# Adaptive-norm hybrid block with mLSTM and gated delta branches and FFN

A Trainium2 kernel in Tile, and a series of changes to it. Each change is traced through the code, then its result is given.

The kernel normalizes and modulates 256 tokens, runs projections for two recurrent branches, merges them through gates, and ends with a gated feed-forward layer and a final norm. Large products go through `fjob` and `tjob`, generators that load weights into `raw` tiles, split them on ScalarE and VectorE into F32R halves `wh` and `wl`, and accumulate three matmuls per block into PSUM tiles of tag `acc`. `tjob` keeps one PSUM tile per 128 tokens with 512 output columns, and `fjob` keeps 128 features by 256 tokens. Callbacks named `done` evacuate the sums, some into DRAM tiles that later stages reload. Tile dependencies and slot counts per tag order the engines, `order` pins chosen instructions to program order, and generators interleave independent work.

## The inputs

The reference program's inputs, by name, type and shape:

~~~text
x: float32 [1, 256, 2048]
c: float32 [1, 2048]
ada_w: float32 [1, 2048, 12288]
ada_b: float32 [1, 12288]
norm_mix_w: float32 [1, 2048]
w_in: float32 [1, 2048, 18512]
mlstm_b_i: float32 [1, 2, 4]
mlstm_b_f: float32 [1, 2, 4]
mlstm_norm_w: float32 [1, 2048]
gdn_conv_w: float32 [1, 5, 6144]
gdn_A_log: float32 [1, 2, 16]
gdn_dt_bias: float32 [1, 2, 16]
gdn_norm_w: float32 [1, 2048]
w_branch_a: float32 [1, 2048, 2048]
w_branch_b: float32 [1, 2048, 2048]
w_out: float32 [1, 2048, 2048]
norm_ffn_w: float32 [1, 2048]
w_gate_up: float32 [1, 2048, 11264]
w_down: float32 [1, 5632, 2048]
norm_final_w: float32 [2048]
~~~

## The kernel

This version passes the check below. Parts that the changes do not touch are left out, as marked.

~~~python
from contextlib import ExitStack
import numpy as np
import concourse.bass as bass
import concourse.tile as tile
from concourse import mybir
from concourse._compat import with_exitstack
F32 = mybir.dt.float32
F32R = mybir.dt.float32r
AF = mybir.ActivationFunctionType
ALU = mybir.AluOpType
PSUM = bass.MemoryType.PSUM
P = 128
T = 256
D = 2048
KB = D // P
EPS = 1e-6
NH_A, DK_A, DV_A = 4, 256, 512
NH_B, DK_B = 16, 128
FF = 5632
FB = FF // P
KD = 11
GRP = 4
N0 = 4 + 3 * GRP
PK_ADAB = 0
PK_NMIX = 96
PK_NFFN = 112
PK_MNW = 128
PK_GNW = 144
PK_CONV = 160
PK_GB = 400
PK_ALOG = 401
PK_N = 402
CS_D = 0
CS_ID = 128
CS_SGN = 384
CS_OWN = 385
CS_NEXT = 389
CS_HALF = 393
CS_EVEN = 395
CS_ODD = 396
CS_N = 397
@with_exitstack
def hybrid_block(ctx: ExitStack, tc: tile.TileContext, xr, nfr, crow, pk_d, cst_d, ada2, ada4, win0, winb, wint, wba, wbb, wo, wgu, wd, out, dbg=None):
    nc = tc.nc
    V, S, G, PE = nc.vector, nc.scalar, nc.gpsimd, nc.tensor
    def pool(stack, name, bufs=1, **kw):
        return stack.enter_context(tc.tile_pool(name=name, bufs=bufs, **kw))
# ... lines 48 to 52 left out
    crp = pool(ctx, "crp")
    bigA = pool(sa, "bigA", 2, side="right")
    def big(p, dt, name):
        return p.tile([P, KB, T], dt, tag="b16", name=name)
    def order(ins, yes=True):
        return tc.keep_in_program_order(ins) if yes else ins
    def gps(name):
        return g_ps.tile([P, 512], F32, tag="g", name=name)
    row_c = crp.tile([P, D + 2], F32, name="crow")
    pk = cp.tile([P, PK_N], F32, name="pk")
    cst = cp.tile([P, CS_N], F32, name="cst")
    cp.tile([P, 20], F32, name="edge")
    c1 = st.tile([1, D], F32, tag="raw", bufs=3, name="c1")
# ... lines 66 to 70 left out
    ones = cp.tile([P, P], F32, name="ones")
    V.memset(ones, 1.0)
    ones1 = ones[:, 0:1]
    epsc = cp.tile([P, 1], F32, name="epsc")
    V.memset(epsc, EPS)
    mod = cp.tile([P, 96], F32, name="mod")
    V.memset(row_c[:, D:], 1.0)
    def c_row(g):
        pc_ = acc_ps.tile([P, 512], F32, tag="acc", name=f"crow{g}")
        order(PE.matmul(pc_, ones[0:1], c1[:, g * 512 : (g + 1) * 512], start=True, stop=True))
        order(S.activation(row_c[:, g * 512 : (g + 1) * 512], pc_, AF.Silu))
    def ada_part(part, row_c):
        c0 = part * KB
        for b in range(KB):
            raw = st.tile([P, D], F32, tag="raw", bufs=3, name=f"ada{part}_{b}")
            nc.sync.dma_start(raw, ada4[part - 2, b])
            V.scalar_tensor_tensor(raw, raw, 1.0, row_c[:, :D], ALU.mult, ALU.mult, accum_out=mod[:, c0 + b : c0 + b + 1])
            yield True
        V.tensor_tensor(mod[:, c0 : c0 + KB], mod[:, c0 : c0 + KB], pk[:, PK_ADAB + c0 : PK_ADAB + c0 + KB], ALU.add)
        yield True
    background = []
    count, every = [0], [0]
    def sums(n=1):
        while n and background:
            if next(background[0], None):
                n -= 1
            else:
                background.pop(0)
    def pump():
        count[0] += 1
        if every[0] and count[0] % every[0] == 0:
            sums()
    def fjob(name, src, done):
        ps = acc_ps.tile([P, 512], F32, tag="acc", name=f"acc_{name}")
        o = ps[:, :T]
        raw = st.tile([P, KB, P], F32, tag="raw", bufs=3, name=f"raw_{name}")
        nc.sync.dma_start(raw, src)
        for k0 in range(0, KB, 8):
            wh = st.tile([P, 8, P], F32R, tag="wh", bufs=3, name=f"wh_{name}_{k0}")
            wl = st.tile([P, 8, P], F32R, tag="wl", bufs=3, name=f"wl_{name}_{k0}")
            S.activation(wh, raw[:, k0 : k0 + 8], AF.Copy)
            V.tensor_tensor(wl, raw[:, k0 : k0 + 8], wh.bitcast(F32), ALU.subtract)
            for k in range(8):
                kk = k0 + k
                PE.matmul(o, wh[:, k], hh[:, kk], start=kk == 0, stop=False)
                PE.matmul(o, wh[:, k], hl[:, kk], start=False, stop=False)
                PE.matmul(o, wl[:, k], hh[:, kk], start=False, stop=kk == KB - 1)
            if k0:
                pump()
                done(o)
            yield True
    def tjob(name, chunks, xh, xl, done, early=0, by_token=None, steps=1):
        raws = {}
        def halves(u, k0):
            if u not in raws:
                raws[u] = st.tile([P, 4, 512], F32, tag="raw", bufs=3, name=f"raw_{name}_{u}")
                nc.sync.dma_start(raws[u], chunks[u])
            wh = st.tile([P, 2, 512], F32R, tag="wh", bufs=3, name=f"wh_{name}_{u}_{k0}")
            wl = st.tile([P, 2, 512], F32R, tag="wl", bufs=3, name=f"wl_{name}_{u}_{k0}")
            order(S.activation(wh, raws[u][:, k0 : k0 + 2], AF.Copy), early)
            order(V.tensor_tensor(wl, raws[u][:, k0 : k0 + 2], wh.bitcast(F32), ALU.subtract), early)
            return wh, wl
        todo = [(u, k0) for u in range(len(chunks)) for k0 in (0, 2)]
        made = []
        for i, q in enumerate(todo[:early]):
            made.append(halves(*q))
            if steps > 1 or i == early - 1:
                yield True
        ps = [acc_ps.tile([P, 512], F32, tag="acc", name=f"acc_{name}_{t}") for t in range(2)]
        last = 4 * len(chunks) - 1
        if by_token:
            todo = todo[:-2]
        for n, (u, k0) in enumerate(todo):
            wh, wl = made.pop(0) if made else halves(u, k0)
            for k in range(2):
                kk = 4 * u + k0 + k
                for t in range(2):
                    c = slice(t * P, (t + 1) * P)
                    order(PE.matmul(ps[t], xh[:, kk, c], wh[:, k], start=kk == 0, stop=False), early and steps > 1)
                    PE.matmul(ps[t], xl[:, kk, c], wh[:, k], start=False, stop=False)
                    PE.matmul(ps[t], xh[:, kk, c], wl[:, k], start=False, stop=kk == last)
            if k0:
                pump()
                if u == len(chunks) - 1:
                    done(ps)
            yield True
            if early and steps > 1:
                if n + early < len(todo):
                    made.append(halves(*todo[n + early]))
                yield True
        if by_token:
            w = [halves(len(chunks) - 1, k0) for k0 in (0, 2)]
            by_token()
            for t in range(2):
                c = slice(t * P, (t + 1) * P)
                for k in range(4):
                    kk = last - 3 + k
                    wh, wl = (a[:, k % 2] for a in w[k // 2])
                    PE.matmul(ps[t], xh[:, kk, c], wh, start=False, stop=False)
                    PE.matmul(ps[t], xl[:, kk, c], wh, start=False, stop=False)
                    PE.matmul(ps[t], xh[:, kk, c], wl, start=False, stop=kk == last)
                done(t, ps[t])
                yield True
    def run(job):
        for _ in job:
            pass
    fills = []
    def fill(n=1):
        while n and fills:
            if next(fills[0], None):
                n -= 1
            else:
                fills.pop(0)
    def split(hi, lo, v):
        S.activation(hi, v, AF.Copy)
        V.tensor_tensor(lo, v, hi.bitcast(F32), ALU.subtract)
    bT = cp.tile([P, 2, 32], F32, name="bT")
    eT = cp.tile([P, 2, 2, 8], F32, name="eT")
    mT = cp.tile([P, 2, 2, 8], F32, name="mT")
# ... lines 190 to 196 left out
    ob_d = [tc.dram_tile([4, P, T], F32, name=f"ob_d{g}") for g in range(4)]
    inst_d = [tc.dram_tile([64, 32, 32], F32, name=f"inst_d{g}") for g in range(NH_B // GRP)]
    inv_d = [tc.dram_tile([32, 4, 16, 32], F32, name=f"inv_d{g}") for g in range(NH_B // GRP)]
    hh = big(bigA, F32R, "hh")
    hl = big(bigA, F32R, "hl")
    evp = pool(sa, "evp", side="right")
    fr = pool(sx, "fr", side="right")
    Dm = cst[:, CS_D : CS_D + 384]
    heads, parts = {}, {}
    npad = [0]
    NB = 6
    NP_ = 4
    pads = []
    for i in range(NP_):
        pd = fr.tile([P, T + 4], F32, name=f"pad{i}")
        G.memset(pd, 0.0)
        pads.append(pd)
    def decay_load(h):
        al = parts[h][2]
        G.memset(al[:, :, 0:8], 0.0)
        G.dma_start(al[:, :, 8:], alpha_d[:, h].partition_broadcast(P))
    def gdn_conv(h, j, ps):
        if j == 0:
            al = fr.tile([P, 2, T + 8], F32, tag="al", bufs=2, name=f"al{h}")
            kq = fr.tile([P, 2, T], F32, tag="kq", bufs=2, name=f"kq{h}")
            vf = fr.tile([P, T], F32, tag="vf", bufs=2, name=f"vf{h}")
            parts[h] = (kq, vf, al)
            if ps is not None:
                decay_load(h)
        kq, vf, al = parts[h]
        cb = (16 + h, h, 32 + h)[j]
        w = [pk[:, PK_CONV + 5 * cb + i : PK_CONV + 5 * cb + i + 1] for i in range(5)]
        pd = pads[npad[0] % NP_]
        npad[0] += 1
        if ps is not None:
            S.activation(pd[:, 2 : T + 2], ps, AF.Copy)
        cv = fr.tile([P, T], F32, tag="cv", bufs=2, name=f"cv{h}_{j}")
        S.activation(cv, pd[:, 2 : T + 2], AF.Copy, scale=w[2])
        for i in (0, 1, 3, 4):
            V.scalar_tensor_tensor(cv, pd[:, i : i + T], w[i], cv, ALU.mult, ALU.add)
        S.activation(kq[:, j] if j < 2 else vf, cv, AF.Silu)
        if ps is None:
            evict(3 * h + j + 1 + NP_)
    szs = {}
    def keep(dst, fn, name):
        def done(ps):
            ev = evp.tile([P, 2, 512], F32, tag="ev", bufs=2, name=f"ev_{name}")
            for t in range(2):
                S.activation(ev[:, t], ps[t], fn)
            S.dma_start(dst, ev)
        return done
    def keep_f(dst, name):
        def done(ps):
            ev = evp.tile([P, T], F32, tag="evf", bufs=2, name=f"ev_{name}")
            S.activation(ev, ps, AF.Copy)
            S.dma_start(dst, ev)
        return done
    def z_job(g, early=0):
        def done(ps):
            szs[g] = evp.tile([P, 2, 512], F32, tag="sz", bufs=1, name=f"sz{g}")
            for t in range(2):
                S.activation(szs[g][:, t], ps[t], AF.Silu)
        return tjob(f"z{g}", [wint[g, u] for u in range(4)], hh, hl, done, early)
    def b_job(h, j):
        return fjob(f"b{h}_{j}", winb[3 * (h - GRP) + j], lambda ps: gdn_conv(h, j, ps))
    def a_qk(h, j):
        return fjob(f"a{h}_{j}", winb[36 + 4 * h + j], keep_f(kq_d[h][j], f"a{h}_{j}"))
    def a_vo(i, h):
        return tjob(
            f"{'vo'[i]}{h}", [wint[4 + 4 * i + h, u] for u in range(4)], hh, hl,
            keep((v_d, o_d)[i][h], (AF.Copy, AF.Sigmoid)[i], f"{'vo'[i]}{h}"),
        )
    def m_job(i, g):
        return tjob(
            f"m{'ab'[i]}{g}", [wint[12 + 4 * i + g, u] for u in range(4)], hh, hl,
            keep((ma_d, mb_d)[i][g], AF.Sigmoid, f"m{'ab'[i]}{g}"),
        )
    rest = [a_vo(0, h) for h in range(NH_A)]
    for i in range(4):
        rest += [m_job(1, i), a_vo(1, i)] + [a_qk(i, j) for j in range(4) if i or j == 3] + [m_job(0, i)]
    def evict(o):
        if o <= 3 * GRP:
            S.activation(pads[(o - 1) % NP_][:, 2 : T + 2], first[o], AF.Copy)
    def gates(w0, zz, first):
# ... lines 281 to 284 left out
        u = w0.tile([P, T], F32, name="u")
        S.activation(u, zz, AF.Abs)
        S.activation(u, u, AF.Exp, scale=-1.0)
        ea = w0.tile([P, 1], F32, name="ea")
        order(S.activation(ea, pk[:, PK_ALOG : PK_ALOG + 1], AF.Exp))
        tr = w0.tile([P, 2, T], F32, name="tr")
# ... lines 291 to 295 left out
        den = w0.tile([P, T], F32, name="gden")
# ... lines 297 to 302 left out
        s2 = w0.tile([P, T], F32, name="s2")
        V.tensor_tensor(s2, u, u, ALU.mult)
        poly = w0.tile([P, T], F32, name="poly")
# ... lines 306 to 314 left out
        sp = w0.tile([P, T], F32, name="sp")
# ... lines 316 to 322 left out
        mm = w0.tile([P, 2, T + 1], F32, name="mm")
        G.memset(mm[64:72], 0.0)
        R = slice(64, 72)
        V.tensor_tensor_scan(mm[R, 0, 1:], fi[R], zz[R], 0.0, ALU.add, ALU.max)
        V.tensor_tensor_scan(mm[R, 1, 0:T][:, ::-1], fi[R, ::-1], zz[R, ::-1], 0.0, ALU.add, ALU.max)
        ex = w0.tile([P, 2, 3, T], F32, name="ex")
        for v, (cur, prev) in enumerate(((mm[R, 0, 1:], mm[R, 0, 0:T]), (mm[R, 1, 0:T], mm[R, 1, 1:]))):
            V.tensor_tensor(ex[R, v, 0], fi[R], prev, ALU.add)
            V.tensor_tensor(ex[R, v, 0], ex[R, v, 0], cur, ALU.subtract)
            V.tensor_scalar(ex[R, v, 1], cur, -1.0, None, ALU.mult)
            V.tensor_tensor(ex[R, v, 2], zz[R], cur, ALU.subtract)
            yield
        S.activation(ex[R], ex[R], AF.Exp)
# ... lines 336 to 342 left out
        ev0 = w0.tile([P, D + 2], F32, tag="ra", bufs=5, name="ev0")
# ... lines 344 to 359 left out
    with ExitStack() as s0:
        w0 = pool(s0, "w0")
        x = w0.tile([P, KB, T], F32, name="x")
        ss = w0.tile([P, 2], F32, name="ssx")
        rows = w0.tile([P, T], F32, name="rows")
        xt = []
        for t in range(2):
            xt.append(w0.tile([P, D + 2], F32, tag="ra", bufs=5, name=f"xt{t}"))
            order(nc.sync.dma_start(xt[t][:, :D], xr[:, t]))
        junk = hl.rearrange("p b t -> p (b t)")
        c_row(0)
        order(S.activation(junk[:, :D], xt[0][:, :D], AF.Square, accum_out=ss[:, 0:1]))
        for g in (1, 2, 3):
            c_row(g)
        order(V.scalar_tensor_tensor(junk[:, D : 2 * D], xt[1][:, :D], 1.0, xt[1][:, :D], ALU.mult, ALU.mult, accum_out=ss[:, 1:2]))
        order(S.activation(ss, ss, AF.Sqrt, bias=epsc, scale=1.0 / D))
        def loads(b):
            ra = [w0.tile([P, D + 2], F32, tag="ra", bufs=5, name=f"ra{b}_{i}") for i in range(2)]
            raw = st.tile([P, N0, P], F32, tag="raw", bufs=3, name=f"raw0_{b}")
            for i in range(2):
                order(nc.sync.dma_start(ra[i], ada2[b, :, i]))
            order(nc.sync.dma_start(raw, win0[b]))
            return ra, raw
        def scale(b, ra):
            m2 = w0.tile([P, 2], F32, tag="m2", bufs=3, name=f"m2_{b}")
            f = pk[:, PK_NMIX + b : PK_NMIX + b + 1]
            order(V.scalar_tensor_tensor(ra[0], ra[0], f, row_c, ALU.mult, ALU.mult, accum_out=m2[:, 0:1]))
            return m2
        def shift(ra, m2):
            order(V.scalar_tensor_tensor(ra[1], ra[1], 1.0, row_c, ALU.mult, ALU.mult, accum_out=m2[:, 1:2]))
# ... lines 390 to 392 left out
        dg = w0.tile([P, T], F32, name="dgx")
        for t in range(2):
            order(V.tensor_scalar(dg[:, t * P : (t + 1) * P], ident, ss[:, t : t + 1], None, ALU.mult))
        shift(ra, m2)
        for b2 in range(KB // 2):
            px = gps(f"pxx{b2}")
            for e in range(2):
# ... lines 400 to 402 left out
        prow = acc_ps.tile([P, 512], F32, tag="acc", name="prow")
        order(PE.matmul(prow[:, :T], ones, dg, start=True, stop=True))
        order(S.activation(rows, prow[:, :T], AF.Copy))
        banks = [acc_ps.tile([P, 512], F32, tag="acc", name=f"first{i}") for i in range(4)]
        banks += [gps(f"first{i}") for i in range(4, 8)]
        first = [banks[o // 2][:, (o % 2) * T : (o % 2 + 1) * T] for o in range(N0)]
        for b in range(KB):
# ... lines 410 to 413 left out
            if b:
                shift(ra, m2)
            order(S.activation(x[:, b], x[:, b], AF.Identity, bias=m2[:, 1:2]))
            order(S.activation(hh[:, b], x[:, b], AF.Copy))
            for bb in ((b - 1,) if b < KB - 1 else (b - 1, b)):
                if bb >= 0:
                    order(V.tensor_tensor(hl[:, bb], x[:, bb], hh[:, bb].bitcast(F32), ALU.subtract))
            for o in range(N0):
                PE.matmul(
                    first[o], raw[:, o], x[:, b], start=b == 0 and o % 2 == 0, stop=b == KB - 1 and o % 2 == 1
                )
        zj = z_job(0, 3)
        next(zj)
        fills[:] = [zj] + rest
        zz = w0.tile([P, T], F32, name="zz")
        for i, _ in enumerate(gates(w0, zz, first)):
            fill(2 if i in (4, 6, 8, 10) else 1)
    bk = pool(sx, "bk")
    own, nxt, half = cst[:, CS_OWN : CS_OWN + 4], cst[:, CS_NEXT : CS_NEXT + 4], cst[:, CS_HALF : CS_HALF + 2]
    even, odd = cst[:, CS_EVEN : CS_EVEN + 1], cst[:, CS_ODD : CS_ODD + 1]
    ccs = [bk.tile([P, 2, 2, P], F32, name=f"cc{i}") for i in range(NB)]
    R = bk.tile([P, 2, 8, 32], F32, name="R")
    X = bk.tile([P, 2, 8, 2, 32], F32, name="X")
    UL = bk.tile([P, 2, 8, P], F32, name="UL")
    for a in ccs + [X, UL]:
        G.memset(a, 0.0)
    uus = {}
    def gdn_phase1(h):
        if h < GRP:
            decay_load(h)
        kq, vf, al = parts.pop(h)
        dec = fr.tile([P, 2, 384], F32, tag="dec", bufs=1, name=f"dec{h}")
# ... lines 446 to 452 left out
        sq = fr.tile([P, 2, T], F32, tag="sqkq", bufs=1, name=f"sqkq{h}")
# ... lines 454 to 462 left out
        sm = bk.tile([P, 12], F32, tag="sm", bufs=NB + 1, name=f"sm{h}")
        r4, sig, nsg = sm[:, 0:4], sm[:, 4:8], sm[:, 8:12]
        nn = fr.tile([P, 8], F32, tag="nn", bufs=2, name=f"nn{h}")
# ... lines 466 to 473 left out
        vv = bk.tile([P, 2, P], F32, tag="vv", bufs=NB, name=f"vv{h}")
        for t in range(2):
            S.activation(vv[:, t], vps[:, t * P : (t + 1) * P], AF.Copy, scale=nn[:, t : t + 1])
        mi = fr.tile([P, 4, P], F32, tag="mi", bufs=1, name=f"mi{h}")
        mb = fr.tile([P, 2, P], F32, tag="mb", bufs=1, name=f"mb{h}")
        gg = bk.tile([P, 2, P], F32, tag="gg", bufs=NB, name=f"gg{h}")
        at = bk.tile([P, 2, 384], F32, tag="at", bufs=NB, name=f"at{h}")
        for t in range(2):
            ks = gps(f"ks{h}_{t}")
            PE.matmul(ks, kq[:, 0, t * P : (t + 1) * P], kq, start=True, stop=True)
            kk, qk = ks[:, 0:T], ks[:, T:]
            dg = kk[:, t * P : (t + 1) * P]
            fdiag = dec[:, 0, 0:P] if t == 0 else dec[:, 0, 256:384]
            bdiag = dec[:, 1, 256:384] if t == 0 else dec[:, 1, P:256]
            V.scalar_tensor_tensor(mi[:, t], dg, ns3[:, t, 0:1], fdiag, ALU.mult, ALU.mult)
            V.scalar_tensor_tensor(mb[:, t], dg, ns3[:, t, 1:2], bdiag, ALU.mult, ALU.mult)
            if t == 0:
                V.tensor_tensor(gg[:, 0], kk[:, P:], dec[:, 0, P:256], ALU.mult)
                V.tensor_tensor(at[:, 0, 0:256], qk, dec[:, 0, 0:256], ALU.mult)
                V.tensor_tensor(at[:, 1, 256:384], qk[:, 0:P], dec[:, 1, 256:384], ALU.mult)
            else:
                V.tensor_tensor(gg[:, 1], kk[:, 0:P], dec[:, 1, 0:P], ALU.mult)
                V.tensor_tensor(at[:, 0, 256:384], qk[:, P:], dec[:, 0, 256:384], ALU.mult)
                V.tensor_tensor(at[:, 1, 0:256], qk, dec[:, 1, 0:256], ALU.mult)
        V.transpose(mi[:, 2:4].rearrange("p t c -> p (t c)"), mb.rearrange("p t c -> p (t c)"))
        g, hl_ = divmod(h, GRP)
        if g not in uus:
            uus[g] = bk.tile([64, 32, 32], F32, tag="uu", bufs=1, name=f"uu{g}")
# ... lines 502 to 515 left out
        yield
    def gdn_invert(g):
        uu = uus.pop(g)
        tmp = bk.tile([64, 256], F32, tag="utmp", bufs=1, name=f"utmp{g}")
        inv = inv_d[g].rearrange("j b (x h) i -> h (b x) j i", h=GRP)
        def store(rows):
            for e in range(GRP):
                G.dma_start(inv[e, :, rows], uu[16 * e : 16 * e + 16, rows])
        yield
        order(V.memset(uu.rearrange("p j i -> p (j i)")[:, ::33], 1.0))
        size = 0
        for i in range(30, 0, -1):
            w = 31 - i
            t3 = tmp[:, 0 : i * w].rearrange("p (j c) -> p j c", j=i)
            order(V.tensor_tensor(
                t3,
                uu[:, 0:i, i : i + 1].broadcast_to([64, i, w]),
                uu[:, i : i + 1, i + 1 :].broadcast_to([64, i, w]),
                ALU.mult,
            ))
            order(V.tensor_tensor(uu[:, 0:i, i + 1 :], uu[:, 0:i, i + 1 :], t3, ALU.add))
            if i == 16:
                store(slice(16, 32))
            size += i * w + 125
            if size > 720:
                size = 0
                yield
        store(slice(0, 16))
    def gdn_blocks(g):
        cg = bk.tile([P, 2, 512], F32, tag="uu", bufs=1, name=f"cg{g}")
        for b in range(4):
            G.dma_start(cg[32 * b : 32 * b + 32, 0], inv_d[g][:, b].rearrange("j x i -> j (x i)"))
        yield
        order(V.transpose(cg[:, 1], cg[:, 0]))
        F_, Bt, Ft, B_ = (cg[:, i // 2, (i % 2) * 256 : (i % 2 + 1) * 256].rearrange("p (m c) -> p m c", m=8) for i in range(4))
        def mix(dst, a, ca, b, cb):
            order(V.tensor_scalar(dst, b, cb, None, ALU.mult))
            order(V.scalar_tensor_tensor(dst, a, ca, dst, ALU.mult, ALU.add))
        mix(R[:, 0], Ft, even, Bt, odd)
        mix(R[:, 1], B_, even, F_, odd)
        yield
        for i, ab in enumerate(((Ft, Bt), (B_, F_))):
            for b in range(4):
                r = slice(32 * b, 32 * b + 32)
                order(S.activation(X[r, i, :, b % 2], ab[b // 2][r], AF.Copy))
            yield
        for i, a in enumerate((F_, B_)):
            for b in range(4):
                r = slice(32 * b, 32 * b + 32)
                order(S.activation(UL[r, i, :, r], a[r], AF.Copy))
            yield
    def gdn_phase2(g, p):
        hd = [heads.pop(4 * g + 2 * p + e) for e in range(2)]
        te = [(t, e) for t in range(2) for e in range(2)]
        hs = slice(2 * p, 2 * p + 2)
        X4 = X.rearrange("p k (t h) q c -> p k t h q c", t=2)
        UL4 = UL.rearrange("p k (t h) c -> p k t h c", t=2)
        m4 = lambda a: a.rearrange("p (t h c) -> p t h c", t=2, h=2)
        p1 = gps(f"p1_{g}_{p}")
        pt0 = bk.tile([P, 4, P], F32, tag="pt", bufs=2, name=f"pt0_{g}_{p}")
        for i, (t, e) in enumerate(te):
            PE.matmul(p1[:, i * 32 : (i + 1) * 32], hd[e][0][:, 0, t], R[:, 0, 4 * t + 2 * p + e], start=True, stop=True)
        V.tensor_tensor(
# ... lines 579 to 583 left out
        p2 = gps(f"p2_{g}_{p}")
        for i, (t, e) in enumerate(te):
            PE.matmul(p2[:, i * 32 : (i + 1) * 32], pt0[:, i], R[:, 1, 4 * t + 2 * p + e], start=True, stop=True)
        E_ = p2[:, 0:P]
        Et = bk.tile([P, P], F32, tag="Et", bufs=1, name=f"Et{g}_{p}")
# ... lines 589 to 595 left out
        pt1 = bk.tile([P, 4, P], F32, tag="pt", bufs=2, name=f"pt1_{g}_{p}")
        for i, (t, e) in enumerate(te):
            PE.matmul(p3[:, i * 64 : (i + 1) * 64], hd[e][0][:, 1, t], X[:, 0, 4 * t + 2 * p + e], start=True, stop=True)
        V.tensor_tensor(
# ... lines 600 to 607 left out
        p4 = gps(f"p4_{g}_{p}")
        for i, (t, e) in enumerate(te):
            PE.matmul(p4[:, i * 64 : (i + 1) * 64], pt1[:, i], X[:, 1, 4 * t + 2 * p + e], start=True, stop=True)
        S.activation(UL4[0:64, 0, :, hs, 64:128], m4(p4[0:64, 0 : 2 * P]), AF.Copy)
        V.tensor_copy(UL4[64:128, 1, :, hs, 0:64], m4(p4[64:128, 0 : 2 * P]))
        yield
        z = bk.tile([P, 2, 4, P], F32, tag="z", bufs=1, name=f"z{g}_{p}")
        r = bk.tile([P, 2, 2, P], F32, tag="r", bufs=1, name=f"r{g}_{p}")
        pair4 = lambda ps: ps.rearrange("p (e k c) -> p e k c", e=2, k=2)
        def apply(name, rhs, t0, t1):
            ps = pair4(gps(f"{name}_{g}_{p}"))
            for e in range(2):
                PE.matmul(ps[:, e, 0], UL4[:, 0, t0, 2 * p + e], rhs(e)[:, 0], start=True, stop=True)
                PE.matmul(ps[:, e, 1], UL4[:, 1, t1, 2 * p + e], rhs(e)[:, 1], start=True, stop=True)
            for e in range(2):
                sg3 = hd[e][5]
                S.activation(z[:, e, t0], ps[:, e, 0], AF.Copy, scale=sg3[:, t0, 0:1])
                S.activation(z[:, e, 2 + t1], ps[:, e, 1], AF.Copy, scale=sg3[:, t1, 1:2])
# ... lines 626 to 652 left out
        for e, on in enumerate(ons):
# ... lines 654 to 656 left out
            obt = bk.tile([P, T], F32, tag="obt", bufs=2, name=f"obt{h}")
# ... lines 658 to 660 left out
    def gdn_norm(g, h, hl_, po, r4):
        on = bk.tile([P, 2, P], F32, tag="on", bufs=2, name=f"on{h}")
        so = bk.tile([P, 6], F32, tag="so", bufs=2, name=f"so{h}")
# ... lines 664 to 676 left out
        return on
    def steps(*gens):
        gens = list(gens)
        while gens:
            gens = [g for g in gens if next(g, "end") != "end"]
            if gens:
                yield
    def drive(gen, n=2):
        for _ in gen:
            fill(n)
    def stream(h0):
        todo = []
        def piece():
            for q in list(todo):
                q[0] -= 1
                if not q[0]:
                    todo.remove(q)
                    next(heads1[q[1]])
# ... lines 695 to 719 left out
    def invert(g):
        gen = gdn_invert(g)
        next(gen)
        fill(4)
        for _ in gen:
            fill(1)
# ... lines 726 to 753 left out
    pool(sc, "edgeC").tile([P, 56], F32, name="edgeC")
# ... lines 755 to 757 left out
    def o_load(g):
        o4 = ml.tile([P, 4, T], F32, tag="o4", bufs=2, name=f"o4_{g}")
        G.dma_start(o4, ob_d[g].rearrange("h p t -> p h t"))
        return o4
    def o_split(g, o4):
        order(S.activation(obh[:, 4 * g : 4 * g + 4], o4, AF.Copy))
        order(V.tensor_tensor(obl[:, 4 * g : 4 * g + 4], o4, obh[:, 4 * g : 4 * g + 4].bitcast(F32), ALU.subtract))
    def mlstm(h):
        kq = ml.tile([P, 4, T], F32, tag="mkq", bufs=2, name=f"mkq{h}")
        G.dma_start(kq, kq_d[h].rearrange("j p t -> p j t"))
        vt = ml.tile([P, 2, DV_A], F32, tag="vt", bufs=2, name=f"vt{h}")
        G.dma_start(vt, v_d[h])
        so = ml.tile([P, 2, DV_A], F32, tag="so", bufs=2, name=f"sgo{h}")
        G.dma_start(so, o_d[h])
        bc = ml.tile([P, 2, T], F32, tag="bc", bufs=2, name=f"bc{h}")
# ... lines 773 to 775 left out
        dec = ml.tile([P, 2, 384], F32, tag="mdec", bufs=2, name=f"mdec{h}")
# ... lines 777 to 810 left out
        dn = ml.tile([P, 2, 2], F32, tag="dn", bufs=2, name=f"dn{h}")
# ... lines 812 to 815 left out
        hs = ml.tile([P, 2, DV_A], F32, tag="hs", bufs=2, name=f"hs{h}")
        sq = ml.tile([P, DV_A], F32, tag="sqh", bufs=2, name=f"sqh{h}")
        ss = ml.tile([P, 2], F32, tag="ssh", bufs=2, name=f"ssh{h}")
# ... lines 819 to 848 left out
    def y_b(g):
        gt = ml.tile([P, 2, 512], F32, tag="gt", bufs=2, name=f"gtb{g}")
        nc.sync.dma_start(gt, mb_d[g])
        def done(ps):
            for t in range(2):
                V.tensor_tensor(mg[:, t, g * 512 : (g + 1) * 512], gt[:, t], ps[t], ALU.mult)
        return tjob(f"yb{g}", [wbb[g, u] for u in range(4)], obh, obl, done)
    def y_a(g, mgh, mgl):
        gt = ml.tile([P, 2, 512], F32, tag="gt", bufs=2, name=f"gta{g}")
        nc.sync.dma_start(gt, ma_d[g])
        def done(ps):
            c = slice(g * 512, (g + 1) * 512)
            for t in range(2):
                V.tensor_tensor(gt[:, t], gt[:, t], ps[t], ALU.mult)
                V.tensor_tensor(mg[:, t, c], mg[:, t, c], gt[:, t], ALU.add)
            for e2 in range(2):
                px = gps(f"pxm{g}_{e2}")
                for e in range(2):
                    f = 2 * e2 + e
                    for t in range(2):
                        PE.transpose(
                            px[:, e * T + t * P : e * T + (t + 1) * P], mg[:, t, g * 512 + f * P : g * 512 + (f + 1) * P], ident
                        )
                b = 4 * g + 2 * e2
                split(mgh[:, b : b + 2], mgl[:, b : b + 2], px.rearrange("p (e t) -> p e t", e=2))
        return tjob(f"ya{g}", [wba[g, u] for u in range(4)], hah, hal, done)
    def y_bs():
        for g in range(4):
            yield from y_b(g)
# ... lines 878 to 893 left out
    pool(sd, "edgeD", side="right").tile([P, 48], F32, name="edgeD")
# ... lines 895 to 897 left out
    mg = mgp.tile([P, 2, D], F32, name="mg")
# ... lines 899 to 917 left out
    x1 = xp.tile([P, 2, D], F32, name="x1")
    S.dma_start(x1, xr)
    def row(part, dst, rp):
        for g in range(4):
            dg = rp.tile([P, 4, P], F32, tag="dg", bufs=2, name=f"dg{part}_{g}")
            for e in range(4):
                c = part * KB + 4 * g + e
                V.tensor_scalar(dg[:, e], ident, mod[:, c : c + 1], None, ALU.mult)
            pr = gps(f"row{part}_{g}")
            PE.matmul(pr, ones, dg.rearrange("p e c -> p (e c)"), start=True, stop=True)
            S.activation(dst[:, g * 512 : (g + 1) * 512], pr, AF.Copy)
    gm = wp.tile([P, D], F32, name="gm")
    row(2, gm, wp)
    def residual(t, g, ps, gate, ss, rp, hold=False):
        c = slice(g * 512, (g + 1) * 512)
        tm = rp.tile([P, 512], F32, tag="tm", bufs=2, name=f"tm{ss.name}_{t}_{g}")
        order(V.tensor_tensor(tm, ps, gate[:, c], ALU.mult), hold)
        order(V.tensor_tensor(x1[:, t, c], x1[:, t, c], tm, ALU.add), hold)
        order(S.activation(tm, x1[:, t, c], AF.Square, accum_out=ss[:, t, g : g + 1]), hold)
    def root():
        order(S.activation(rs1[:, 2:3], ones1, AF.Sqrt))
    def token_rstd(ss, rs, t):
        r = rs[:, t : t + 1]
        order(V.tensor_reduce(r, ss[:, t], mybir.AxisListType.X, ALU.add))
        order(S.activation(r, r, AF.Sqrt, bias=epsc, scale=1.0 / D))
        order(V.reciprocal(r, r))
    ss1 = xp.tile([P, 2, 4], F32, name="ss1")
    rs1 = xp.tile([P, 3], F32, name="rs1")
    sgs, later, xns, hfs = {}, {}, {}, {}
    class Late:
        def __init__(self, key):
            self.key = key
        def __getitem__(self, i):
            return later[self.key][i]
    def gate_done(j):
        def done(ps):
            sgs[j] = later["pool"].tile([P, 2, 512], F32, tag="sg", bufs=2, name=f"sg{j}")
            for t in range(2):
                S.activation(sgs[j][:, t], ps[t], AF.Silu)
        return done
    def gate(j):
        return tjob(f"gt{j}", [wgu[j, 0, u] for u in range(4)], Late("h"), Late("l"), gate_done(j), 0 if j else 2, steps=2)
    gt0 = gate(0)
    affn = xp.tile([P, KB], F32, name="affn")
    for g in range(4):
        def done_o(*a, g=g):
            for t, ps in [a] if g == 3 else enumerate(a[0]):
                residual(t, g, ps, gm, ss1, wp, g == 3)
                if g == 3:
                    token_rstd(ss1, rs1, t)
# ... lines 968 to 983 left out
    pool(ctx, "edgeF").tile([P, 56], F32, name="edgeF")
# ... lines 985 to 987 left out
    hfh = hp.tile([P, KB, T], F32R, name="hfh")
    hfl = hp.tile([P, KB, T], F32R, name="hfl")
    later.update(pool=hp, h=hfh, l=hfl)
    ffh = fp.tile([P, FB, T], F32R, name="ffh")
    ffl = fp.tile([P, FB, T], F32R, name="ffl")
    def normed(q, t, parts, eng):
        if q not in xns:
            xns[q] = hp.tile([P, 2, 512], F32, tag="sg", bufs=2, name=f"xn{q}")
        o, i = xns[q][:, t, parts], x1[:, t, q * 512 + parts.start : q * 512 + parts.stop]
        if eng is V:
            order(V.tensor_scalar(o, i, rs1[:, t : t + 1], None, ALU.mult))
        else:
            order(S.activation(o, i, AF.Copy, scale=rs1[:, t : t + 1]))
    def moved(b):
        px = gps(f"pxn{b}")
        for t in range(2):
            f = b % 4 * P
            order(PE.transpose(px[:, t * P : (t + 1) * P], xns[b // 4][:, t, f : f + P], ident))
        hfs[b] = hp.tile([P, T], F32, tag="hf", bufs=2, name=f"hf{b}")
        f, m = affn[:, b : b + 1], mod[:, 3 * KB + b : 3 * KB + b + 1]
        if b % 2 and b > 2:
            order(S.activation(hfs[b], px[:, 0:T], AF.Identity, scale=f, bias=m))
        else:
            order(V.tensor_scalar(hfs[b], px[:, 0:T], f, m, ALU.mult, ALU.add))
        order(S.activation(hfh[:, b], hfs[b], AF.Copy))
    def low(b):
        order(V.tensor_tensor(hfl[:, b], hfs.pop(b), hfh[:, b].bitcast(F32), ALU.subtract))
# ... lines 1015 to 1024 left out
    moved(3)
    for b in range(2, KB, 2):
        next(gt0)
        low(b)
        low(b + 1)
        next(gt0)
        if b % 4 == 2 and b < 12:
            for t in range(2):
                normed(b // 4 + 1, t, slice(0, 512), S)
        for e in (b + 2, b + 3):
            if e < KB:
                moved(e)
    next(gt0)
    every[0] = 4
    for j in range(FB // 4):
        run(gate(j) if j else gt0)
        sg = sgs.pop(j)
        run(tjob(f"up{j}", [wgu[j, 1, u] for u in range(4)], hfh, hfl,
                 lambda ps: [V.tensor_tensor(sg[:, t], sg[:, t], ps[t], ALU.mult) for t in range(2)]))
        for e2 in range(2):
            px = gps(f"pxf{j}_{e2}")
# ... lines 1046 to 1053 left out
    gf = dp.tile([P, D], F32, name="gf")
    nf = dp.tile([P, D], F32, name="nf")
# ... lines 1056 to 1058 left out
    ss2 = xp.tile([P, 2, 4], F32, name="ss2")
    rs2 = xp.tile([P, 2], F32, name="rs2")
    def finish(t):
# ... lines 1062 to 1071 left out
        for g in (2, 0, 3, 1):
            c = slice(g * 512, (g + 1) * 512)
            order(nc.sync.dma_start(out[:, t, c], x1[:, t, c]))
    for g in range(4):
        c = slice(g * 512, (g + 1) * 512)
        def done_d(*a, g=g):
            for t, ps in [a] if g == 3 else enumerate(a[0]):
                residual(t, g, ps, gf, ss2, dp, g == 3)
                if g == 3:
                    finish(t)
        run(tjob(f"d{g}", [wd[g, u] for u in range(KD)], ffh, ffl, done_d, by_token=root if g == 3 else None))
        if g < 3:
            for t in range(2):
                V.tensor_tensor(x1[:, t, c], x1[:, t, c], nf[:, c], ALU.mult)
def _blocks(w, nb, kb=KB):
    k, n = w.shape
    return np.ascontiguousarray(w.reshape(kb, P, nb, P).transpose(2, 1, 0, 3))
def _groups(w):
    k, n = w.shape
    return np.ascontiguousarray(w.reshape(k // 512, 4, P, n // 512, 512).transpose(3, 0, 2, 1, 4))
def _fm(v):
    return v.reshape(-1, P).T
def _arrays(x, c, ada_w, ada_b, norm_mix_w, w_in, mlstm_b_i, mlstm_b_f, mlstm_norm_w, gdn_conv_w,
            gdn_A_log, gdn_dt_bias, gdn_norm_w, w_branch_a, w_branch_b, w_out, norm_ffn_w,
            w_gate_up, w_down, norm_final_w):
    pk = np.zeros((P, PK_N), np.float32)
    pk[:, PK_ADAB : PK_ADAB + 96] = _fm(ada_b[0])
    pk[:, PK_NMIX : PK_NMIX + 16] = _fm(norm_mix_w[0])
    pk[:, PK_NFFN : PK_NFFN + 16] = _fm(norm_ffn_w[0])
    pk[:, PK_MNW : PK_MNW + 16] = _fm(mlstm_norm_w[0])
    pk[:, PK_GNW : PK_GNW + 16] = _fm(gdn_norm_w[0])
    pk[:, PK_CONV : PK_CONV + 240] = gdn_conv_w[0].reshape(5, 48, P).transpose(2, 1, 0).reshape(P, 240)
    pk[32:64, PK_GB] = gdn_dt_bias[0].reshape(32)
    pk[64:72, PK_GB] = mlstm_b_i[0].reshape(8)
    pk[96:104, PK_GB] = mlstm_b_f[0].reshape(8)
    pk[32:64, PK_ALOG] = gdn_A_log[0].reshape(32)
    cst = np.zeros((P, CS_N), np.float32)
    cst[:, CS_ID : CS_ID + P] = np.eye(P)
    r = np.arange(P)
    cst[:, CS_SGN] = np.where(r >= 96, -1.0, 1.0)
    for b in range(4):
        cst[:, CS_OWN + b] = r // 32 == b
# ... lines 1114 to 1118 left out
    w = w_in[0]
    col = lambda o, n=P: np.arange(o, o + n)
    parts = []
    for h in range(NH_B):
        for s in (1, 0, 2):
            parts.append(col(6160 + s * 2048 + h * P))
    for h in range(NH_A):
        parts += [col(1024 + h * 256, 256), col(h * 256, 256)]
    gate = np.zeros((D, P), np.float32)
    gate[:, 0:32] = w[:, 14352:14384]
    gate[:, 32:64] = w[:, 14384:14416]
    gate[:, 64:72] = w[:, 6144:6152]
    gate[:, 96:104] = w[:, 6152:6160]
    perm = np.concatenate(parts)
    win = np.concatenate([_blocks(gate, 1), _blocks(w[:, perm], 64)], 0)
    wint = np.concatenate([_groups(w[:, o : o + 2048]) for o in (12304, 2048, 4096, 14416, 16464)], 0)
    adaT = ada_w[0].T.reshape(6, KB, P, D)
    bias = np.zeros((2, KB, P, 2), np.float32)
    bias[:, :, :, 0] = ada_b[0].reshape(6, KB, P)[1::-1]
    bias[0, :, :, 1] = 1.0
    gu = w_gate_up[0].reshape(4, 4, P, 2, KD, 512).transpose(4, 3, 0, 2, 1, 5)
    return {
        "xr": np.ascontiguousarray(x[0].reshape(2, P, D).transpose(1, 0, 2)),
        "nfr": np.ascontiguousarray(norm_final_w),
        "crow": np.ascontiguousarray(c[0]),
        "pk": pk,
        "cst": cst,
        "ada2": np.ascontiguousarray(np.concatenate([adaT[1::-1], bias], 3).transpose(1, 2, 0, 3)),
        "ada4": np.ascontiguousarray(adaT[2:]),
        "win0": np.ascontiguousarray(win[[*range(13), 49, 50, 51]].transpose(2, 1, 0, 3)),
        "winb": np.ascontiguousarray(win[13:]),
        "wint": wint,
        "wba": _groups(w_branch_a[0]),
        "wbb": _groups(w_branch_b[0]),
        "wo": _groups(w_out[0]),
        "wgu": np.ascontiguousarray(gu),
        "wd": _groups(w_down[0]),
    }
def kernel(**inputs):
    import concourse.bacc as _bacc
    from concourse.bass_utils import run_bass_kernel_spmd as _run
    arrays = _arrays(**{k: np.asarray(v) for k, v in inputs.items()})
    nc = _bacc.Bacc("TRN2", target_bir_lowering=False, num_devices=1)
    args = [
        nc.dram_tensor(name, a.shape, mybir.dt.from_np(a.dtype), kind="ExternalInput").ap() for name, a in arrays.items()
    ]
    args.append(nc.dram_tensor("outT", (P, 2, D), F32, kind="ExternalOutput").ap())
    with tile.TileContext(nc) as tc:
        hybrid_block(tc, *args)
    r = _run(nc, [arrays], core_ids=[0])
    o = r.results[0]["outT"]
    return np.ascontiguousarray(o.transpose(1, 0, 2).reshape(T, D))[None]
~~~

## The check

Each version is built for the chip and then run in the instruction-level simulator with its race detector on. The run must end, and the outputs must be finite and agree with the reference within bounds. A version can fail by a data race (a PSUM bank conflict among them), a semaphore race, a deadlock, NaN or inf, wrong values, a read of memory that it has not written, or a refusal by the build. The simulator fills memory that was never written with NaN and refuses most reads of bytes that still belong to an earlier tile. Tile gives a tile its slot at its first write; tiles of one tag take their slots in the order in which the code first writes them, while other ready work may be reordered; a deadlock over slots is found when the kernel is built.

## Change 1, to the kernel above

~~~diff
--- before.py
+++ after.py
@@ -54,6 +54,10 @@
     bigA = pool(sa, "bigA", 2, side="right")
     def big(p, dt, name):
         return p.tile([P, KB, T], dt, tag="b16", name=name)
+    def tok(x, kk, t):
+        return x[:, kk, t * P : (t + 1) * P]
+    def turns(a):
+        return a.rearrange("p (a b) -> p b a", a=2)
     def order(ins, yes=True):
         return tc.keep_in_program_order(ins) if yes else ins
     def gps(name):
@@ -162,13 +166,12 @@
             w = [halves(len(chunks) - 1, k0) for k0 in (0, 2)]
             by_token()
             for t in range(2):
-                c = slice(t * P, (t + 1) * P)
                 for k in range(4):
                     kk = last - 3 + k
-                    wh, wl = (a[:, k % 2] for a in w[k // 2])
-                    PE.matmul(ps[t], xh[:, kk, c], wh, start=False, stop=False)
-                    PE.matmul(ps[t], xl[:, kk, c], wh, start=False, stop=False)
-                    PE.matmul(ps[t], xh[:, kk, c], wl, start=False, stop=kk == last)
+                    wh, wl = (turns(a[:, k % 2]) for a in w[k // 2])
+                    PE.matmul(ps[t], tok(xh, kk, t), wh, start=False, stop=False)
+                    PE.matmul(ps[t], tok(xl, kk, t), wh, start=False, stop=False)
+                    PE.matmul(ps[t], tok(xh, kk, t), wl, start=False, stop=kk == last)
                 done(t, ps[t])
                 yield True
     def run(job):
@@ -229,7 +232,7 @@
         pd = pads[npad[0] % NP_]
         npad[0] += 1
         if ps is not None:
-            S.activation(pd[:, 2 : T + 2], ps, AF.Copy)
+            S.activation(pd[:, 2 : T + 2].rearrange("p (a b) -> p a b", a=2), ps, AF.Copy)
         cv = fr.tile([P, T], F32, tag="cv", bufs=2, name=f"cv{h}_{j}")
         S.activation(cv, pd[:, 2 : T + 2], AF.Copy, scale=w[2])
         for i in (0, 1, 3, 4):
@@ -248,7 +251,7 @@
     def keep_f(dst, name):
         def done(ps):
             ev = evp.tile([P, T], F32, tag="evf", bufs=2, name=f"ev_{name}")
-            S.activation(ev, ps, AF.Copy)
+            S.activation(ev.rearrange("p (a b) -> p a b", a=2), ps, AF.Copy)
             S.dma_start(dst, ev)
         return done
     def z_job(g, early=0):
@@ -1088,7 +1091,8 @@
     return np.ascontiguousarray(w.reshape(kb, P, nb, P).transpose(2, 1, 0, 3))
 def _groups(w):
     k, n = w.shape
-    return np.ascontiguousarray(w.reshape(k // 512, 4, P, n // 512, 512).transpose(3, 0, 2, 1, 4))
+    a = w.reshape(k // 512, 4, P, n // 512, 256, 2).transpose(3, 0, 2, 1, 5, 4)
+    return np.ascontiguousarray(a).reshape(n // 512, k // 512, P, 4, 512)
 def _fm(v):
     return v.reshape(-1, P).T
 def _arrays(x, c, ada_w, ada_b, norm_mix_w, w_in, mlstm_b_i, mlstm_b_f, mlstm_norm_w, gdn_conv_w,
@@ -1136,7 +1140,7 @@
     bias = np.zeros((2, KB, P, 2), np.float32)
     bias[:, :, :, 0] = ada_b[0].reshape(6, KB, P)[1::-1]
     bias[0, :, :, 1] = 1.0
-    gu = w_gate_up[0].reshape(4, 4, P, 2, KD, 512).transpose(4, 3, 0, 2, 1, 5)
+    gu = w_gate_up[0].reshape(4, 4, P, 2, KD, 256, 2).transpose(4, 3, 0, 2, 1, 6, 5)
     return {
         "xr": np.ascontiguousarray(x[0].reshape(2, P, D).transpose(1, 0, 2)),
         "nfr": np.ascontiguousarray(norm_final_w),
@@ -1151,7 +1155,7 @@
         "wba": _groups(w_branch_a[0]),
         "wbb": _groups(w_branch_b[0]),
         "wo": _groups(w_out[0]),
-        "wgu": np.ascontiguousarray(gu),
+        "wgu": np.ascontiguousarray(gu).reshape(KD, 2, 4, P, 4, 512),
         "wd": _groups(w_down[0]),
     }
 def kernel(**inputs):
~~~

The change packs the weights from `_groups` and `wgu` with even columns before odd ones, reads them through `turns` in the `by_token` tail of `tjob`, and writes two `fjob` evacuations through split views. Two things are to be checked: whether the main loop of `tjob` and its tail put the same column at each position of `ps[t]`, and whether `S.activation` pairs `ps` with the split output element for element.

`_groups` now applies `transpose(3, 0, 2, 1, 5, 4)` over columns split as 256, 2, so stored position a*256+b of a block holds column 2b+a. `halves` copies `raws[u]` position by position, so `wh` and `wl` keep that order. The main loop of `tjob` streams plain `wh[:, k]`: position 1 of `ps[t]` receives column 2. The tail streams `turns(...)`, whose position 2b+a reads stored a*256+b, so there position 1 receives column 1. For `d3`, `KD` = 11 gives 22 halves, 20 of them in the main loop: `kk` 0 to 39 add column 2 at position 1 and `kk` 40 to 43 add column 1.

`pd[:, 2 : T + 2]` and `ev`, split as 2 by 128, still cover 256 contiguous elements in order. Flat `ps` has 256, so element a*128+b meets itself and this place holds.

`residual` adds `ps` times `gate[:, c]` to `x1[:, t, c]`, which was loaded from `xr` in original column order. Even `d0`, wholly main loop, puts column 2 where column 1 belongs; only positions 0 and 511 of its 512 get their own column, so the output values are wrong.

Verdict: it gives wrong values.

Result: the version gave wrong values.

~~~text
output 0 (1, 256, 2048): relative error 1.415e+00 (under 2e-2 is asked for); farthest at (0, 228, 1203): -30.61255645751953 for 10.903740882873535
~~~

## Change 2, to the kernel above

~~~diff
--- before.py
+++ after.py
@@ -54,6 +54,10 @@
     bigA = pool(sa, "bigA", 2, side="right")
     def big(p, dt, name):
         return p.tile([P, KB, T], dt, tag="b16", name=name)
+    def tok(x, kk, t):
+        return x[:, kk, t * P : (t + 1) * P]
+    def turns(a):
+        return a.rearrange("p (a b) -> p b a", a=2)
     def order(ins, yes=True):
         return tc.keep_in_program_order(ins) if yes else ins
     def gps(name):
@@ -145,10 +149,9 @@
             for k in range(2):
                 kk = 4 * u + k0 + k
                 for t in range(2):
-                    c = slice(t * P, (t + 1) * P)
-                    order(PE.matmul(ps[t], xh[:, kk, c], wh[:, k], start=kk == 0, stop=False), early and steps > 1)
-                    PE.matmul(ps[t], xl[:, kk, c], wh[:, k], start=False, stop=False)
-                    PE.matmul(ps[t], xh[:, kk, c], wl[:, k], start=False, stop=kk == last)
+                    order(PE.matmul(ps[t], tok(xh, kk, t), turns(wh[:, k]), start=kk == 0, stop=False), early and steps > 1)
+                    PE.matmul(ps[t], tok(xl, kk, t), turns(wh[:, k]), start=False, stop=False)
+                    PE.matmul(ps[t], tok(xh, kk, t), turns(wl[:, k]), start=False, stop=kk == last)
             if k0:
                 pump()
                 if u == len(chunks) - 1:
@@ -162,13 +165,12 @@
             w = [halves(len(chunks) - 1, k0) for k0 in (0, 2)]
             by_token()
             for t in range(2):
-                c = slice(t * P, (t + 1) * P)
                 for k in range(4):
                     kk = last - 3 + k
-                    wh, wl = (a[:, k % 2] for a in w[k // 2])
-                    PE.matmul(ps[t], xh[:, kk, c], wh, start=False, stop=False)
-                    PE.matmul(ps[t], xl[:, kk, c], wh, start=False, stop=False)
-                    PE.matmul(ps[t], xh[:, kk, c], wl, start=False, stop=kk == last)
+                    wh, wl = (turns(a[:, k % 2]) for a in w[k // 2])
+                    PE.matmul(ps[t], tok(xh, kk, t), wh, start=False, stop=False)
+                    PE.matmul(ps[t], tok(xl, kk, t), wh, start=False, stop=False)
+                    PE.matmul(ps[t], tok(xh, kk, t), wl, start=False, stop=kk == last)
                 done(t, ps[t])
                 yield True
     def run(job):
@@ -229,7 +231,7 @@
         pd = pads[npad[0] % NP_]
         npad[0] += 1
         if ps is not None:
-            S.activation(pd[:, 2 : T + 2], ps, AF.Copy)
+            S.activation(pd[:, 2 : T + 2].rearrange("p (a b) -> p a b", a=2), ps, AF.Copy)
         cv = fr.tile([P, T], F32, tag="cv", bufs=2, name=f"cv{h}_{j}")
         S.activation(cv, pd[:, 2 : T + 2], AF.Copy, scale=w[2])
         for i in (0, 1, 3, 4):
@@ -248,7 +250,7 @@
     def keep_f(dst, name):
         def done(ps):
             ev = evp.tile([P, T], F32, tag="evf", bufs=2, name=f"ev_{name}")
-            S.activation(ev, ps, AF.Copy)
+            S.activation(ev.rearrange("p (a b) -> p a b", a=2), ps, AF.Copy)
             S.dma_start(dst, ev)
         return done
     def z_job(g, early=0):
@@ -1088,7 +1090,8 @@
     return np.ascontiguousarray(w.reshape(kb, P, nb, P).transpose(2, 1, 0, 3))
 def _groups(w):
     k, n = w.shape
-    return np.ascontiguousarray(w.reshape(k // 512, 4, P, n // 512, 512).transpose(3, 0, 2, 1, 4))
+    a = w.reshape(k // 512, 4, P, n // 512, 256, 2).transpose(3, 0, 2, 1, 5, 4)
+    return np.ascontiguousarray(a).reshape(n // 512, k // 512, P, 4, 512)
 def _fm(v):
     return v.reshape(-1, P).T
 def _arrays(x, c, ada_w, ada_b, norm_mix_w, w_in, mlstm_b_i, mlstm_b_f, mlstm_norm_w, gdn_conv_w,
@@ -1136,7 +1139,7 @@
     bias = np.zeros((2, KB, P, 2), np.float32)
     bias[:, :, :, 0] = ada_b[0].reshape(6, KB, P)[1::-1]
     bias[0, :, :, 1] = 1.0
-    gu = w_gate_up[0].reshape(4, 4, P, 2, KD, 512).transpose(4, 3, 0, 2, 1, 5)
+    gu = w_gate_up[0].reshape(4, 4, P, 2, KD, 256, 2).transpose(4, 3, 0, 2, 1, 6, 5)
     return {
         "xr": np.ascontiguousarray(x[0].reshape(2, P, D).transpose(1, 0, 2)),
         "nfr": np.ascontiguousarray(norm_final_w),
@@ -1151,7 +1154,7 @@
         "wba": _groups(w_branch_a[0]),
         "wbb": _groups(w_branch_b[0]),
         "wo": _groups(w_out[0]),
-        "wgu": np.ascontiguousarray(gu),
+        "wgu": np.ascontiguousarray(gu).reshape(KD, 2, 4, P, 4, 512),
         "wd": _groups(w_down[0]),
     }
 def kernel(**inputs):
~~~

The change packs the weights from `_groups` and `wgu` with even columns before odd ones, reads them through `turns` in all `tjob` matmuls, and splits two evacuation outputs. Two things are to be checked: whether `turns` restores the original column order for every array that `tjob` reads, and whether the split outputs in `gdn_conv` and `keep_f` receive the elements of the flat `ps` in the same order.

`_groups` stores column 2b+a of each 512-column block at position a*256+b, and it makes `wint`, `wba`, `wbb`, `wo` and `wd`. For `wgu`, `transpose(4, 3, 0, 2, 1, 6, 5)` puts the parity axis before the 256 axis in the same way, and the reshape to `(KD, 2, 4, P, 4, 512)` joins them. `halves` works position by position. `turns` yields, at position 2b+a, stored element a*256+b, which is column 2b+a. All three matmuls of the main loop and all three of the tail use it, so position c of `ps[t]` sums column c throughout. `tok` forms the same slice as before, also for `Late`, whose `__getitem__` passes the index on. `fjob` reads `winb`, packed by the unaltered `_blocks`.

In `gdn_conv` and `keep_f` the output view has 2 by 128 elements with steps 128 and 1. The Trainium skill's page "SBUF — State Buffer" describes an operand as a start address with step and count pairs. Both sides walk 256 elements per partition in ascending order, so element a*128+b of `ps` lands at a*128+b, and later flat reads of `pd` and `ev` find token order.

Verdict: it passes the check.

Result: the version passed the check.

## Change 3, on top of change 2

~~~diff
--- before.py
+++ after.py
@@ -116,12 +116,12 @@
             V.tensor_tensor(wl, raw[:, k0 : k0 + 8], wh.bitcast(F32), ALU.subtract)
             for k in range(8):
                 kk = k0 + k
-                PE.matmul(o, wh[:, k], hh[:, kk], start=kk == 0, stop=False)
-                PE.matmul(o, wh[:, k], hl[:, kk], start=False, stop=False)
-                PE.matmul(o, wl[:, k], hh[:, kk], start=False, stop=kk == KB - 1)
+                PE.matmul(o, wh[:, k], turns(hh[:, kk]), start=kk == 0, stop=False)
+                PE.matmul(o, wh[:, k], turns(hl[:, kk]), start=False, stop=False)
+                PE.matmul(o, wl[:, k], turns(hh[:, kk]), start=False, stop=kk == KB - 1)
             if k0:
                 pump()
-                done(o)
+                done(o.rearrange("p (b a) -> p a b", a=2))
             yield True
     def tjob(name, chunks, xh, xl, done, early=0, by_token=None, steps=1):
         raws = {}
~~~

The change makes the `fjob` matmuls stream `hh` and `hl` through `turns`, and hands `done` a rearranged view of `o`. Two things are to be checked: whether `o.rearrange("p (b a) -> p a b", a=2)` puts the columns that `turns` interleaved back in token order, and whether the outputs written in `gdn_conv` and `keep_f` match that view in shape and element order.

`hh[:, kk]` holds 256 tokens. `turns` splits them as a*128+b and walks b outside and a inside, so moving position 2b+a is token a*128+b. All three matmuls in `fjob` use that order, for `hh`, `hl` and `hh` again, so column 2b+a of `o` sums one token across all 16 blocks. `o.rearrange("p (b a) -> p a b", a=2)` reads, at index (a, b), column 2b+a, which is token a*128+b. Token 1 lies in column 2 and token 128 in column 1, and the view returns both to their places.

The view is 2 by 128. `gdn_conv` writes `pd[:, 2 : T + 2].rearrange("p (a b) -> p a b", a=2)` and `keep_f` writes `ev` split the same way. Both shapes are 2 by 128, and index (a, b) of the output is flat element a*128+b, so token a*128+b lands at its own offset.

The convolution then reads shifted slices of `pd` in token order, and `S.dma_start(dst, ev)` stores tokens in order. The `start` and `stop` conditions are unchanged: one start at `kk == 0`, one stop on the last `wl` matmul.

Verdict: it passes the check.

Result: the version passed the check.

## Change 4, to the kernel above

~~~diff
--- before.py
+++ after.py
@@ -1088,7 +1088,8 @@
     return np.ascontiguousarray(w.reshape(kb, P, nb, P).transpose(2, 1, 0, 3))
 def _groups(w):
     k, n = w.shape
-    return np.ascontiguousarray(w.reshape(k // 512, 4, P, n // 512, 512).transpose(3, 0, 2, 1, 4))
+    a = w.reshape(k // 512, 4, P, n // 512, 256, 2).transpose(3, 0, 2, 1, 5, 4)
+    return np.ascontiguousarray(a).reshape(n // 512, k // 512, P, 4, 512)
 def _fm(v):
     return v.reshape(-1, P).T
 def _arrays(x, c, ada_w, ada_b, norm_mix_w, w_in, mlstm_b_i, mlstm_b_f, mlstm_norm_w, gdn_conv_w,
~~~

The change makes `_groups` store each block of 512 columns with the even columns before the odd ones, and alters nothing in the kernel body. Two things are to be checked: whether the columns of `ps[t]` that `wh[:, k]` produces stand in the order that `residual` and the other `done` callbacks assume, and whether features made from `wint` still meet their matching rows in `wba` and later weights.

`_groups` splits 512 columns as 256, 2 and stores parity first: position a*256+b holds column 2b+a. `halves` keeps positions, and `tjob` streams `wh[:, k]` and `wl[:, k]` as stored, so in the jobs that `_groups` feeds position 1 of `ps[t]` sums column 2 and position 256 sums column 1. In the `d` jobs, `residual` multiplies `ps` by `gate[:, c]` and adds the product to `x1[:, t, c]`. `x1` was loaded from `xr` in original order, so the update for column 2 is added to column 1. Only positions 0 and 511 of each 512 keep their column.

`wint` comes from `_groups` too, so `keep` stores feature 2b+a at position a*256+b. In `y_a` the gate `gt` and the product from `wba` are permuted alike, so each multiplication pairs equal features. The transposes then carry position 1 of `mg`, which is feature 2, to partition 1 of block 4g in `mgh`. The row axes `k // 512, 4, P` of `_groups` keep original order, so the row of `wo` for that place belongs to feature 1.

Both places break, and `out` is copied from `x1` with misplaced sums.

Verdict: it gives wrong values.

Result: the version gave wrong values.

~~~text
output 0 (1, 256, 2048): relative error 1.413e+00 (under 2e-2 is asked for); farthest at (0, 131, 1869): 23.140352249145508 for -15.27620792388916
~~~

## Change 5, on top of change 3

~~~diff
--- before.py
+++ after.py
@@ -1139,7 +1139,7 @@
     bias = np.zeros((2, KB, P, 2), np.float32)
     bias[:, :, :, 0] = ada_b[0].reshape(6, KB, P)[1::-1]
     bias[0, :, :, 1] = 1.0
-    gu = w_gate_up[0].reshape(4, 4, P, 2, KD, 256, 2).transpose(4, 3, 0, 2, 1, 6, 5)
+    gu = w_gate_up[0].reshape(4, 4, P, 2, KD, 512).transpose(4, 3, 0, 2, 1, 5)
     return {
         "xr": np.ascontiguousarray(x[0].reshape(2, P, D).transpose(1, 0, 2)),
         "nfr": np.ascontiguousarray(norm_final_w),
~~~

The change packs `wgu` with each group of 512 columns in original order again, while `tjob` keeps reading every weight through `turns`. Two things are to be checked: whether the columns that `turns` yields for the gate and up jobs stand in the feature order the rest of the kernel assumes, and whether the features stored in `ffh` and `ffl` meet their matching rows of `wd`.

`gu` now splits the columns as `2, KD, 512` and keeps the 512 in original order, so stored position a*256+b is column a*256+b. `tjob` still streams `turns(wh[:, k])` and `turns(wl[:, k])`, which yield stored a*256+b at position 2b+a. Position 1 of `ps[t]` therefore sums column 256, and position 2 sums column 1. Position 2b+a equals a*256+b only at 0 and 511, so 510 of 512 features of every gate and up job are displaced.

`gate_done` and the `up` callback see the same displacement, so `sg[:, t]` times `ps[t]` still pairs equal features. The product at position 1 of group j is feature 512j+256. No line between `sg` and the `d` jobs is altered, and in the version it starts from position 1 carried feature 512j+1, so `ffh` and `ffl` now hold feature 512j+256 in that place.

`wd` comes from `_groups`, whose row axes `k // 512, 4, P` keep original order. The row that meets the place is 512j+1. The `d` matmuls multiply features by rows of other features, and `residual` adds the wrong sums to `x1`.

Verdict: it gives wrong values.

Result: the version gave wrong values.

~~~text
output 0 (1, 256, 2048): relative error 1.198e+00 (under 2e-2 is asked for); farthest at (0, 6, 1596): -28.913816452026367 for 14.991676330566406
~~~

## Change 6, on top of change 3

~~~diff
--- before.py
+++ after.py
@@ -55,7 +55,11 @@
     def big(p, dt, name):
         return p.tile([P, KB, T], dt, tag="b16", name=name)
     def tok(x, kk, t):
+        if x is hh or x is hl:
+            return x[:, kk // 2, t, kk % 2]
         return x[:, kk, t * P : (t + 1) * P]
+    def both(x, kk):
+        return x[:, kk // 2, :, kk % 2]
     def turns(a):
         return a.rearrange("p (a b) -> p b a", a=2)
     def order(ins, yes=True):
@@ -115,10 +119,10 @@
             S.activation(wh, raw[:, k0 : k0 + 8], AF.Copy)
             V.tensor_tensor(wl, raw[:, k0 : k0 + 8], wh.bitcast(F32), ALU.subtract)
             for k in range(8):
-                kk = k0 + k
-                PE.matmul(o, wh[:, k], turns(hh[:, kk]), start=kk == 0, stop=False)
-                PE.matmul(o, wh[:, k], turns(hl[:, kk]), start=False, stop=False)
-                PE.matmul(o, wl[:, k], turns(hh[:, kk]), start=False, stop=kk == KB - 1)
+                for i, x in enumerate((hh, hl)):
+                    PE.matmul(o, wh[:, k], both(x, k0 + k).rearrange("p a b -> p b a"), start=k0 + k + i == 0, stop=False)
+            for k in range(8):
+                PE.matmul(o, wl[:, k], both(hh, k0 + k).rearrange("p a b -> p b a"), start=False, stop=k0 + k == KB - 1)
             if k0:
                 pump()
                 done(o.rearrange("p (b a) -> p a b", a=2))
@@ -146,12 +150,12 @@
             todo = todo[:-2]
         for n, (u, k0) in enumerate(todo):
             wh, wl = made.pop(0) if made else halves(u, k0)
-            for k in range(2):
-                kk = 4 * u + k0 + k
-                for t in range(2):
-                    order(PE.matmul(ps[t], tok(xh, kk, t), turns(wh[:, k]), start=kk == 0, stop=False), early and steps > 1)
-                    PE.matmul(ps[t], tok(xl, kk, t), turns(wh[:, k]), start=False, stop=False)
-                    PE.matmul(ps[t], tok(xh, kk, t), turns(wl[:, k]), start=False, stop=kk == last)
+            kt = [(4 * u + k0 + k, k, t) for k in range(2) for t in range(2)]
+            for kk, k, t in kt:
+                order(PE.matmul(ps[t], tok(xh, kk, t), turns(wh[:, k]), start=kk == 0, stop=False), early and steps > 1)
+                PE.matmul(ps[t], tok(xl, kk, t), turns(wh[:, k]), start=False, stop=False)
+            for kk, k, t in kt:
+                PE.matmul(ps[t], tok(xh, kk, t), turns(wl[:, k]), start=False, stop=kk == last)
             if k0:
                 pump()
                 if u == len(chunks) - 1:
@@ -167,10 +171,12 @@
             for t in range(2):
                 for k in range(4):
                     kk = last - 3 + k
-                    wh, wl = (turns(a[:, k % 2]) for a in w[k // 2])
+                    wh = turns(w[k // 2][0][:, k % 2])
                     PE.matmul(ps[t], tok(xh, kk, t), wh, start=False, stop=False)
                     PE.matmul(ps[t], tok(xl, kk, t), wh, start=False, stop=False)
-                    PE.matmul(ps[t], tok(xh, kk, t), wl, start=False, stop=kk == last)
+                for k in range(4):
+                    kk = last - 3 + k
+                    PE.matmul(ps[t], tok(xh, kk, t), turns(w[k // 2][1][:, k % 2]), start=False, stop=kk == last)
                 done(t, ps[t])
                 yield True
     def run(job):
@@ -199,8 +205,7 @@
     ob_d = [tc.dram_tile([4, P, T], F32, name=f"ob_d{g}") for g in range(4)]
     inst_d = [tc.dram_tile([64, 32, 32], F32, name=f"inst_d{g}") for g in range(NH_B // GRP)]
     inv_d = [tc.dram_tile([32, 4, 16, 32], F32, name=f"inv_d{g}") for g in range(NH_B // GRP)]
-    hh = big(bigA, F32R, "hh")
-    hl = big(bigA, F32R, "hl")
+    hh, hl = (bigA.tile([P, KB // 2, 2, 2, P], F32R, tag="b16", name=n) for n in ("hh", "hl"))
     evp = pool(sa, "evp", side="right")
     fr = pool(sx, "fr", side="right")
     Dm = cst[:, CS_D : CS_D + 384]
@@ -368,7 +373,7 @@
         for t in range(2):
             xt.append(w0.tile([P, D + 2], F32, tag="ra", bufs=5, name=f"xt{t}"))
             order(nc.sync.dma_start(xt[t][:, :D], xr[:, t]))
-        junk = hl.rearrange("p b t -> p (b t)")
+        junk = hl.rearrange("p k a i b -> p (k a i b)")
         c_row(0)
         order(S.activation(junk[:, :D], xt[0][:, :D], AF.Square, accum_out=ss[:, 0:1]))
         for g in (1, 2, 3):
@@ -416,10 +421,11 @@
             if b:
                 shift(ra, m2)
             order(S.activation(x[:, b], x[:, b], AF.Identity, bias=m2[:, 1:2]))
-            order(S.activation(hh[:, b], x[:, b], AF.Copy))
+            two = lambda a: a.rearrange("p (a b) -> p a b", a=2)
+            order(S.activation(both(hh, b), two(x[:, b]), AF.Copy))
             for bb in ((b - 1,) if b < KB - 1 else (b - 1, b)):
                 if bb >= 0:
-                    order(V.tensor_tensor(hl[:, bb], x[:, bb], hh[:, bb].bitcast(F32), ALU.subtract))
+                    order(V.tensor_tensor(both(hl, bb), two(x[:, bb]), both(hh, bb).bitcast(F32), ALU.subtract))
             for o in range(N0):
                 PE.matmul(
                     first[o], raw[:, o], x[:, b], start=b == 0 and o % 2 == 0, stop=b == KB - 1 and o % 2 == 1
~~~

The change stores `hh` and `hl` with pairs of blocks interleaved by token half, reads them through `tok` and `both`, and issues the `wl` matmuls after the `wh` ones. Two things are to be checked: whether every access to `hh` and `hl` finds the block and token half that `both` wrote, and whether each accumulation into `o` and `ps[t]` still starts with its only `start=True` matmul.

The tiles have axes pair, token half, parity and 128, which is 8*2*2*128 = 4096 elements, as before. `both(x, kk)` selects pair `kk // 2` and parity `kk % 2` and leaves 2 by 128. The writes of `hh` and `hl` pair it with `two(x[:, b])`, so token a*128+i of block b lands at half a, place i. `tok` picks half `t` of the same pair and parity, which is tokens t*128 onward. In `fjob`, `rearrange("p a b -> p b a")` puts token a*128+b at column 2b+a, which the view given to `done` undoes. `junk` is all 4096 elements flat, so `junk[:, D : 2 * D]` still fits.

In `fjob`, `start=k0 + k + i == 0` is true once, for block 0 with `hh`, the first of 48 matmuls. In `tjob`, `kt` begins with `kk` 0 for `t` 0 and 1, so each `ps[t]`, a full bank, is started by its first matmul. The tail has no start. The Trainium skill's page "PSUM — Partial Sum Buffer" states that matmuls without that flag add where bits are set. Every `wl` matmul follows, and the last block carries `stop`.

Verdict: it passes the check.

Result: the version passed the check.

## Change 7, on top of change 3

~~~diff
--- before.py
+++ after.py
@@ -165,12 +165,13 @@
             w = [halves(len(chunks) - 1, k0) for k0 in (0, 2)]
             by_token()
             for t in range(2):
+                c = slice(t * P, (t + 1) * P)
                 for k in range(4):
                     kk = last - 3 + k
-                    wh, wl = (turns(a[:, k % 2]) for a in w[k // 2])
-                    PE.matmul(ps[t], tok(xh, kk, t), wh, start=False, stop=False)
-                    PE.matmul(ps[t], tok(xl, kk, t), wh, start=False, stop=False)
-                    PE.matmul(ps[t], tok(xh, kk, t), wl, start=False, stop=kk == last)
+                    wh, wl = (a[:, k % 2] for a in w[k // 2])
+                    PE.matmul(ps[t], xh[:, kk, c], wh, start=False, stop=False)
+                    PE.matmul(ps[t], xl[:, kk, c], wh, start=False, stop=False)
+                    PE.matmul(ps[t], xh[:, kk, c], wl, start=False, stop=kk == last)
                 done(t, ps[t])
                 yield True
     def run(job):
~~~

The change makes the `by_token` tail of `tjob` read its weight halves and tokens by plain slices instead of through `turns` and `tok`, leaving the main loop as it is. Two things are to be checked: whether the tail adds each weight column to the position of `ps[t]` where the main loop accumulated that column, and whether `residual` finds those columns in the order of `gate` and `x1`.

In the version it starts from, position a*256+b of each stored block holds column 2b+a, and the main loop streams `turns(wh[:, k])`, so position c of `ps[t]` sums column c. The tail now takes `wh, wl = (a[:, k % 2] for a in w[k // 2])` without `turns`, so position a*256+b receives column 2b+a. The token slices `xh[:, kk, c]` and `xl[:, kk, c]` equal what `tok` formed, so only the weight order differs. For `d3`, `last` is 43: the main loop runs 20 halves, `kk` 0 to 39, and the tail runs `kk` 40 to 43. At position 1 of `ps[t]`, 40 blocks add column 1 and 4 blocks add column 2. Only positions 0 and 511 stay consistent.

`residual` reads position q of `ps` as column 1536+q: `gate[:, c]` and `x1[:, t, c]` are both sliced with `c` from 1536 to 2047. At position 1 it adds a sum for column 1537 whose last 512 rows belong to column 1538.

Neither order of `gate` fits such a mixed sum. At least 510 of the last 512 columns of `x1` take wrong values, and `finish` follows on them.

Verdict: it gives wrong values.

Result: the version gave wrong values.

~~~text
output 0 (1, 256, 2048): relative error 4.711e-01 (under 2e-2 is asked for); farthest at (0, 2, 1596): 16.271753311157227 for -0.7188013195991516
~~~
